# A change to a kernel

A Trainium2 kernel in raw Bass. Each change is traced through the code before it is run; then its result is given, and at the end why.

## The inputs

From the reference program:

~~~python
D_MODEL = 1024
BATCH = 1
SEQ = 256
DEPTH = 1
M_HEADS = 4
M_V_WIDTH = 2 * D_MODEL
M_QK_WIDTH = D_MODEL
M_DV = M_V_WIDTH // M_HEADS
M_DK = M_QK_WIDTH // M_HEADS
M_CHUNK = 128
CONV_K = 4
A_HEADS = D_MODEL // 128
A_DH = 64
A_QK_WIDTH = A_HEADS * 2 * A_DH
A_V_WIDTH = A_HEADS * 2 * A_DH
Q_BLOCK = 128
REL_BUCKETS = 32
REL_MAX_DIST = 128
EPS = 1e-6
SPLITS = (M_QK_WIDTH, M_QK_WIDTH, M_V_WIDTH, M_V_WIDTH, M_V_WIDTH, M_HEADS, M_HEADS,
          A_QK_WIDTH, A_QK_WIDTH, A_V_WIDTH, A_V_WIDTH, D_MODEL, D_MODEL)
N_IN = 3 * M_QK_WIDTH - M_QK_WIDTH + 3 * M_V_WIDTH + 2 * M_HEADS + 2 * A_QK_WIDTH + 2 * A_V_WIDTH + 2 * D_MODEL
GRID_W = 64
CTX_LEN = 256
CONV_WIDTH = D_MODEL // 2
RET_HEADS = 4
RET_HEAD_DIM = (D_MODEL - CONV_WIDTH) // RET_HEADS
RET_WIDTH = RET_HEADS * RET_HEAD_DIM
MIX_WIDTH = CONV_WIDTH + RET_WIDTH
RET_CHUNK = 128
ROPE_BASE = 10000.0
N_EXPERTS = 16
EC_CAPACITY_FACTOR = 2
D_EXPERT = 2 * D_MODEL
RMS_EPS = 1e-6
GN_EPS = 1e-6
def setup_inputs(seed=0):
    out = dict(first_inputs(seed))
    for name, value in second_inputs(seed + 1).items():
        if name != "x":
            out[name + "_2"] = value
    return out
def setup_inputs(seed=0):
    import zlib
    import numpy as np
    out = dict(_drawn_inputs(seed))
    spreads = {}
    factors = {'conv_b': 8.0,
     'lam_q1': 8.0,
     'lam_q2': 8.0,
     'anorm_g': 3.077,
     'post_ffn_g_2': 4.016,
     'conv_b_2': 3.101,
     'ret_norm_g_2': 2.87,
     'b_router_2': 8.0}
    for name, (base, spread) in spreads.items():
        noise = np.random.default_rng([zlib.crc32(name.encode()), seed]).standard_normal(out[name].shape)
        drawn = base * np.exp(spread * noise) if base else spread * noise
        out[name] = __import__('jax').numpy.asarray(drawn.astype(out[name].dtype))
    for name, factor in factors.items():
        out[name] = (out[name] * factor).astype(out[name].dtype)
    return out
~~~

## The kernel

This version passes the check below. Parts that the changes do not touch are left out, as marked.

~~~python
from contextlib import ExitStack
import math
import numpy as np
import concourse.bass as bass
from concourse import mybir
F32 = mybir.dt.float32
F32R = mybir.dt.float32r
ALU = mybir.AluOpType
ACT = mybir.ActivationFunctionType
AX = mybir.AxisListType.X
P = 128
T = 256
NT = T // P
D = 1024
KD = D // P
W = 512
MH, MDV, MDK = 4, 512, 256
AH, ADH = 8, 64
RH, RD = 4, 128
NBUCKET, MAXDIST = 32, 128
NE, CAP, DE = 16, 32, 2048
EPS = 1e-6
# ... lines 23 to 29 left out
ROWS, COLS, CONST, EARLY, LATE = {}, {}, {}, {}, {}
def _lay(table, *items):
    at = 0
# ... lines 33 to 104 left out
HALVES = []
def _halves():
    def add(name, kp, first, last, step):
        HALVES.append((SLOT[name], kp, first, last, step))
    for s, (name, *_) in enumerate(SLOTS):
        n = 8 if name in ("PM0", "PM1") else 4
        if name in ("WO0", "WP0"):
            other = SLOTS[s + 1][0]
            order = (0, 1, 2, 3) if name == "WO0" else (2, 3, 0, 1)
# ... lines 114 to 116 left out
        elif name not in ("WO1", "WP1"):
# ... lines 118 to 135 left out
    after = {}
# ... lines 137 to 144 left out
def _bank_uses():
# ... lines 146 to 152 left out
    misc = {4: [], 5: [], 6: [], 7: ["R0", "R1", "R2", "R3", "R4"]}
# ... lines 154 to 166 left out
    for h in range(MH):
        misc[4].append(f"HF{2 * h}")
        misc[5].append(f"HF{2 * h + 1}")
        if h == 3:
            break
    for q in range(4):
        misc[4 + q % 2].append(f"AF{q}")
    for q in range(4):
        misc[4 + q % 2].append(f"CF{q}")
    for q in range(4):
        misc[4 + q % 2].append(f"YF{q}")
    for q in range(4):
        misc[4 + q].append(f"XF{q}")
    for q in range(2):
        misc[4 + q].append(f"QF{q}")
    for q in range(2):
        misc[4 + q].append(f"KF{q}")
    for q in range(2):
        misc[6 + q].append(f"ST{q}")
    for h in range(RH):
        misc[4 + h % 2].append(f"RS{h}")
    for q in range(2):
        misc[6 + q].append(f"RV{q}")
    for q in range(2):
        misc[4 + q].append(f"RF{q}")
    for t in range(NT):
# ... lines 193 to 199 stand in the diff
BANK_USES = _bank_uses()
USE = {name: (b, i) for b, names in BANK_USES.items() for i, name in enumerate(names)}
WT_STEPS = ((34, 3), (36, 2), (36, 3), (37, 0))
NCH = 12
E_SLOTS = 9
E_ORDER = (66, "HT", 82, "ring2", "ring0", "WS0", "WS2", 50, 16)
class Order:
    def __init__(self, e, own):
        self.e, self.own, self.n, self.counts, self.behind = e, own, 0, {}, None
    def mark(self, to):
        if to is None:
            self.n += 1
            return self.own, self.n
# ... lines 213 to 216 left out
def build(nc, dram, out):
    ctx = ExitStack()
    with ctx:
        sems = {}
        def S(name):
            if name not in sems:
                sems[name] = ctx.enter_context(nc.semaphore(name))
            return sems[name]
        FULL = [S(f"full{b}") for b in range(8)]
        FREE = [S(f"free{b}") for b in range(8)]
        def full(name):
            return FULL[USE[name][0]], USE[name][1] + 1
        def free(name):
            return FREE[USE[name][0]], USE[name][1] + 1
        MEM_AT = 16512
        RING_AT, WS_AT, HT_AT, X_AT, ARENA_AT, KEEP_AT = 0, 32, 64, 80, 88, 200
# ... lines 233 to 242 left out
        def at(kb, *shape, dtype=F32):
            return buf(ARENA_AT + kb, *shape, dtype=dtype)
        kept = [0]
        def small(*shape, dtype=F32):
            n = int(np.prod(shape))
            v = buf(KEEP_AT + kept[0] / KB, *shape, dtype=dtype)
            kept[0] += (n + 7) // 8 * 8
            assert kept[0] <= 1998
            return v
        ps = ctx.enter_context(nc.psum_tensor("ps", [P, 8, W], F32))
# ... lines 253 to 256 left out
        HTH, HTL = buf(HT_AT, KD, T, dtype=F32R), buf(HT_AT + 8, KD, T, dtype=F32R)
        X = buf(X_AT, NT, D)
        const, cols = small(CONST["all"][1]), small(COLS["all"][1])
# ... lines 260 to 266 stand in the diff
        mx, sm = small(2, NT), small(2, NT)
# ... lines 268 to 277 stand in the diff
        def row(name):
            a, m = ROWS[name]
            return dram["rows"][a:a + m]
        ident, iota, causal = (part(const, CONST, n) for n in ("ident", "iota", "causal"))
# ... lines 282 to 286 left out
        XN, XJ = at(66, NT, D), at(74, NT, D)
        HS = [at(108 + 2 * i, W) for i in range(2)]
        QT, KT = at(0, KD, T), at(8, KD, T)
        HM = at(16, NT, 2 * D)
# ... lines 291 to 293 left out
        QAT, KAT, VAN, BIAS = at(50, AH, T), at(58, AH, T), at(66, NT, D), at(74, AH, T)
        BREV, HA = at(82, AH, T), at(82, NT, D)
# ... lines 296 to 301 left out
        brow, lam4 = at(102, 2 * T)[0:AH, :], at(104, 4 * ADH)
        ABIAS, AGAIN = at(108, W), at(110, W)
        SGM, SGA = at(0, NT, D), at(8, NT, D)
# ... lines 305 to 307 left out
        CXN, CJ = at(90, NT, D), at(98, D)
        CTH, CTL = at(66, KD, T, dtype=F32R), at(74, KD, T, dtype=F32R)
        GATE, FG, G1, SH2R = at(16, D), at(20, D), at(24, D), at(28, D)
        XJ2, X2N = at(8, NT, D), at(0, NT, D)
        late = at(32, LATE["all"][1])
        SC2R, GG2 = at(20, D), at(108, D)
# ... lines 314 to 318 left out
        SF, rg = at(43, 2, RH * RD), at(47, W)
        RP = [at(102 + 2 * i, NT, T) for i in range(2)]
        RY, RSQ = at(90, NT, W), at(94, NT, W)
        CVC, CVU, CVM = at(82, 4, T), at(86, 4, T), at(98, 4, T)
# ... lines 323 to 332 stand in the diff
        OPERAND = {"H": (HTH, HTL), "HM": (HMH, HML), "HA": (HAH, HAL), "Y": (YTH, YTL), "C": (CTH, CTL),
                   "H2": (HTH, HTL), "MIX": (MXH, MXL)}
        def operand_ready(kind, kp):
# ... lines 336 to 340 left out
        def half_done(g):
            s, kp, first, last, step = HALVES[g]
            return full(SLOTS[s][0] + "b") if last else (S("p_half"), HALF_COUNT[g])
# ... lines 344 to 361 left out
        def chunk_src(e_, c):
            if c < 8:
                w_ = dram["w_gate"] if c < 4 else dram["w_up"]
                return w_[e_, 256 * (c % 4):256 * (c % 4) + 256, :].rearrange("(p b) n -> p (b n)", b=2)
            return dram["w_down"][e_, 512 * (c - 8):512 * (c - 8) + 512, :].rearrange("(p b) n -> p (b n)", b=4)
        block = ctx.enter_context(nc.Block())
        @block.sync
        def _(e):
            e.dma_start(X, dram["x"].rearrange("(t p) d -> p t d", p=P)).then_inc(S("x_in"), 16)
# ... lines 371 to 387 left out
            ring_load(0)
            ada0(7)
            for i in range(1, len(LOADS)):
# ... lines 391 to 397 stand in the diff
            e.wait_ge(*full("CBb"))
            expert_load(1)
            e.wait_ge(*full("RF1"))
# ... lines 401 to 410 left out
            e.wait_ge(S("v_h2"), NT)
            expert_load(8)
            for c in range(E_SLOTS, NE * NCH):
# ... lines 414 to 420 stand in the diff
            def begin(name):
                b, i = USE[name]
                assert opened[b] == i, (name, opened[b], i)
                opened[b] += 1
                if i:
                    e.wait_ge(FREE[b], i)
                return b
            def mm(o, lhsT, rhs, start, stop):
                return e.matmul(o, lhsT, rhs, start=start, stop=stop, skip_group_check=True)
            def flip(o, i):
                k = i.shape[0]
                return e.transpose(o, i, ident[0:k, 0:k])
            def flip_pair(name, src, k):
                b = begin(name)
                for i in range(2):
                    for t in range(NT):
                        ins = flip(ps[:, b, i * T + t * P:i * T + (t + 1) * P], src[:, t, (k + i) * P:(k + i + 1) * P])
                ins.then_inc(FULL[b], 1)
            def half(g, ts):
                s, kp, first, last, step = HALVES[g]
# ... lines 441 to 444 left out
                if first and ts[0] == 0:
# ... lines 446 to 449 left out
                if kind == "N":
                    for t in ts:
# ... lines 452 to 457 left out
                        if last:
                            ins.then_inc(FULL[bank], 1)
                else:
                    for kk in range(2):
                        k = 2 * kp + kk
                        for j in range(4):
# ... lines 464 to 468 left out
                            if last and kk == 1 and j % 2 == 1:
                                ins.then_inc(FULL[bank], 1)
                if not last and ts[-1] == NT - 1:
                    ins.then_inc(S("p_half"), 1)
            def ada(a):
# ... lines 474 to 485 left out
                ins.then_inc(FULL[7] if a in ADA_LAST else S("p_ada"), 1)
            def gates():
# ... lines 488 to 494 left out
                ins.then_inc(FULL[6], 1)
            def gate_flips():
# ... lines 497 to 502 left out
                ins.then_inc(FULL[6], 1)
            def gate_rows(i):
# ... lines 505 to 508 left out
                ins.then_inc(FULL[b], 1)
            def bias_turn(j):
                b = begin(f"BT{j}")
                e.wait_ge(S("brev_in"), 16)
                mm(ps[:, b, :], part(early, EARLY, "mirror"), BREV[:, 2 * j:2 * j + 2, :].rearrange("p a b -> p (a b)"),
                   True, True).then_inc(FULL[b], 1)
            def mlstm_scores(h):
# ... lines 516 to 522 left out
                ins.then_inc(FULL[b], 1)
            def mlstm_values(h):
# ... lines 525 to 533 left out
                mm(ps[:, 4, 1:2], p[:, 2 * P:3 * P], ones[:, 0:1], False, True).then_inc(FULL[4], 1)
                mm(ps[:, 5, :], p[:, 0:P], v[0], True, True).then_inc(FULL[5], 1)
                mm(ps[:, 6, :], p[:, P:2 * P], v[0], True, False)
                mm(ps[:, 6, :], p[:, 2 * P:3 * P], v[1], False, True).then_inc(FULL[6], 1)
            def attn_scores(h):
# ... lines 539 to 546 left out
                for m in range(2):
                    r = slice(ADH * m, ADH * (m + 1))
                    mm(ps[:, 4 + m, T:T + P], QAT[r, h, 0:P], KAT[r, h, 0:P], True, True).then_inc(FULL[4 + m], 1)
            def attn_flips(h):
# ... lines 551 to 554 left out
                ins.then_inc(FULL[6], 1)
            def attn_values(h):
# ... lines 557 to 564 left out
                mm(ps[:, 6, P:T], aT[:, P:2 * P], v[1], False, True).then_inc(FULL[6], 1)
            def states(d):
# ... lines 567 to 574 left out
                ins.then_inc(FULL[b], 1)
            def ret_scores(h):
# ... lines 577 to 582 left out
                ins.then_inc(FULL[b], 1)
            def ret_values(h):
# ... lines 585 to 592 left out
                for nt in range(NT):
# ... lines 594 to 598 left out
                    if h == RH - 1:
                        ins.then_inc(FULL[6 + nt], 1)
# ... lines 601 to 610 left out
            ins.then_inc(FULL[7], 1)
# ... lines 612 to 615 left out
            ins.then_inc(FULL[6], 1)
            for g, ts in UNITS:
# ... lines 618 to 621 left out
                if (s, c) == (0, 0):
                    begin("BROW")
                    e.wait_ge(S("bias_in"), 32)
                    mm(ps[0:AH, 5, :], table[0:NBUCKET, :], part(early, EARLY, "onehot", NBUCKET), True, True).then_inc(FULL[5], 1)
# ... lines 626 to 648 left out
                if (s, c) == (21, 2):
# ... lines 650 to 653 left out
                    ins.then_inc(FULL[6], 1)
# ... lines 655 to 701 left out
                if (s, c) == (42, 2):
                    e.wait_ge(S("v_ry"), 1)
# ... lines 704 to 707 left out
            for t in range(NT):
                e.wait_ge(S("v_h2"), t + 1)
                for g in range(2):
                    b = begin(f"H2F{t}{g}")
                    for k in range(4):
                        ins = flip(ps[:, b, k * P:(k + 1) * P], H2[:, t, (4 * g + k) * P:(4 * g + k + 1) * P])
                    ins.then_inc(FULL[b], 1)
                b = begin(f"LG{t}")
                e.wait_ge(S("router_in"), 32)
                for g in range(2):
                    e.wait_ge(*free(f"H2F{t}{g}"))
# ... lines 719 to 737 stand in the diff
                for t in range(NT):
                    for j in range(4):
                        mm(ps[32 * j:32 * j + 32, 0, 0:T], ONE[:, t, :], H2[:, t, j * T:(j + 1) * T], t == 0, t == NT - 1)
                for t in range(NT):
                    ins = flip(ps[:, 1, t * P:(t + 1) * P], Z[:, t, :])
                ins.then_inc(S("p_gath"), 1)
                e.wait_ge(S("a_xs"), x + 1)
                for b in range(2):
                    ins = flip(ps[:, 0, T + b * P:T + (b + 1) * P], XS[:, b::2])
                ins.then_inc(S("p_xt"), 1)
                e.wait_ge(S("a_xt"), x + 1)
                for c in range(8):
# ... lines 750 to 754 left out
                    n = x * NCH + c
                    w = EW[n % E_SLOTS]
                    e.wait_ge(S(f"ew{n % E_SLOTS}"), 16 * (n // E_SLOTS + 1))
                    for b in range(2):
                        for n_ in range(4):
                            ins = mm(ps[32 * n_:32 * n_ + 32, 2 + c // 4, :], XT[:, b, 32 * j:32 * j + 32],
# ... lines 761 to 765 left out
                for b in range(4):
                    ins = flip(ps[:, 4, b * P:(b + 1) * P], HD[:, b::4])
                ins.then_inc(S("p_ht"), 1)
                e.wait_ge(S("a_ht"), x + 1)
                if x:
                    e.wait_ge(S("a_y"), x)
                for c in range(8, NCH):
# ... lines 773 to 780 stand in the diff
                                     w[:, b * D + nd * W:b * D + (nd + 1) * W], j == 0 and b < 2, j == 3 and b >= 2)
                    ins.then_inc(S("p_use"), 1)
# ... lines 783 to 794 stand in the diff
            order = Order(e, S("a_own"))
            def act(o, i, f, scale=1.0, bias=0.0, accum=None, to=None):
                if order.behind:
                    e.wait_ge(*order.behind)
                mark = order.mark(to)
                if accum is None:
                    e.activation(o, i, f, bias=bias, scale=scale).then_inc(mark[0], 1)
                else:
                    e.activation(o, i, f, bias=bias, scale=scale, accum_out=accum).then_inc(mark[0], 1)
                order.behind = mark
            def copy(o, i, to=None, scale=1.0):
                act(o, i, ACT.Copy, scale=scale, to=to)
            def hi(g):
# ... lines 808 to 813 left out
                copy(WHI[g % NWS], slot[:, 2 * (g % 2):2 * (g % 2) + 2, :], to=S("a_hi"))
            def modulate_hi(name, dst, gs, sh):
                q, b = int(name[2]), USE[name][0]
# ... lines 817 to 851 left out
            def conv_silu(name, dst, c0):
                for i in range(2):
                    e.wait_ge(*free(name + "ab"[i]))
                two = dst[:, c0 % KD:c0 % KD + 4, :].rearrange("p a b -> p (a b)")
                act(two, two, ACT.Silu, to=S("a_qk"))
            def gated(name, u0, func):
                for t in range(NT):
# ... lines 859 to 861 left out
                    if u >= 11:
                        last = u - 3
                        e.wait_ge(*((S("v_z"), last - 7) if last < 16 else (S("v_za"), last - 15)))
# ... lines 865 to 886 left out
            for g in range(NHALF):
# ... lines 888 to 1030 left out
                if (s, c) == (41, 2):
                    for t in range(NT):
                        e.wait_ge(*full(f"RV{t}"))
                        copy(RY[:, t, :], ps[:, 6 + t, :], to=free(f"RV{t}"))
                if (s, c) == (42, 0):
                    rows("G2", lambda t: GX[:, t, :], ACT.Silu)
# ... lines 1037 to 1039 left out
                if (s, c) == (43, 1):
                    for q in range(2):
                        e.wait_ge(*free("CB" + "ab"[q]))
                        copy(MXH[:, 2 * q:2 * q + 2, :], CVM[:, 2 * q:2 * q + 2, :], to=S("a_mixc"))
            def first_square(t, n):
                name = f"WP{n}" + "ab"[t]
                e.wait_ge(*full(name))
                act(MJ[n], ps[:, USE[name][0], :], ACT.Square, accum=msq[:, t, n:n + 1], to=S("a_msq"))
            def second_square(t):
                e.wait_ge(S("v_x2"), t + 1)
                act(H2[:, t, :], X[:, t, :], ACT.Square, accum=hsq[:, t:t + 1], to=S("a_hsq"))
            def h2_turned(t):
                for g in range(2):
                    n = f"H2F{t}{g}"
                    e.wait_ge(*full(n))
                    copy(H2T[:, 4 * g:4 * g + 4, t * P:(t + 1) * P], ps[:, USE[n][0], :].rearrange("p (k n) -> p k n", k=4), to=free(n))
# ... lines 1056 to 1061 stand in the diff
            second_square(0)
            first_square(1, 1)
            second_square(1)
            h2_turned(0)
# ... lines 1066 to 1071 stand in the diff
                e.wait_ge(S("p_xt"), x + 1)
                copy(XT.rearrange("p a b -> p (a b)"), ps[:, 0, T:2 * T], to=S("a_xt"))
                e.wait_ge(S("p_use"), x * NCH + 4)
                if x:
                    e.wait_ge(S("v_hd"), x)
                act(SG, ps[:, 2, :], ACT.Silu, to=S("a_sg"))
                e.wait_ge(S("p_ht"), x + 1)
                copy(HTT.rearrange("p a b -> p (a b)"), ps[:, 4, :], to=S("a_ht"))
                e.wait_ge(S("p_use"), (x + 1) * NCH)
                if x:
# ... lines 1082 to 1089 stand in the diff
            def tt(o, a, b, op, to=None):
                if order.behind:
                    e.wait_ge(*order.behind)
                mark = order.mark(to)
                e.tensor_tensor(o, a, b, op).then_inc(mark[0], 1)
                order.behind = mark
            def ts(o, a, s1, s2, op0, op1=None, to=None):
                if order.behind:
                    e.wait_ge(*order.behind)
                mark = order.mark(to)
                if op1 is None:
                    e.tensor_scalar(o, a, s1, None, op0).then_inc(mark[0], 1)
                else:
                    e.tensor_scalar(o, a, s1, s2, op0, op1).then_inc(mark[0], 1)
                order.behind = mark
            def stt(o, a, s, b, op0, op1, to=None):
                if order.behind:
                    e.wait_ge(*order.behind)
                mark = order.mark(to)
                e.scalar_tensor_tensor(out=o, in0=a, scalar=s, in1=b, op0=op0, op1=op1).then_inc(mark[0], 1)
                order.behind = mark
            def recip(o, a, to=None):
                if order.behind:
                    e.wait_ge(*order.behind)
                mark = order.mark(to)
                e.reciprocal(o, a).then_inc(mark[0], 1)
                order.behind = mark
            def copy(o, a, to=None):
                if order.behind:
                    e.wait_ge(*order.behind)
                mark = order.mark(to)
                e.tensor_copy(o, a).then_inc(mark[0], 1)
                order.behind = mark
            def reduce(o, a, op, to=None):
                if order.behind:
                    e.wait_ge(*order.behind)
# ... lines 1126 to 1128 left out
            def scan(o, a, b, op):
                if order.behind:
                    e.wait_ge(*order.behind)
# ... lines 1132 to 1140 left out
            def modulate(name, gs, sh):
                q, b = int(name[2]), USE[name][0]
                e.wait_ge(*full(name))
                for i in range(2):
                    k = 2 * q + i
                    ts(HS[1][:, i * T:(i + 1) * T], ps[:, b, i * T:(i + 1) * T], gs[:, k:k + 1], sh[:, k:k + 1], ALU.mult, ALU.add,
# ... lines 1147 to 1153 left out
            def turned_lo(name, dst, hi, k):
                b = USE[name][0]
# ... lines 1156 to 1160 left out
            def scaled_lo(name, dst, hi, k, g):
                b = USE[name][0]
                e.wait_ge(*full(name))
                turned[0] += 2
                e.wait_ge(S("a_turn"), turned[0])
# ... lines 1166 to 1173 stand in the diff
            def logs_rest(o, x, t1, t2, i):
                if i == 0:
                    ts(t2, t1, 2.0, None, ALU.add)
                    recip(t2, t2)
                if i == 1:
                    tt(t1, t1, t2, ALU.mult)
                    tt(t2, t1, t1, ALU.mult)
                    ts(o, t2, 1.0 / 15, None, ALU.mult)
                    stt(o, o, 1.0 / 13, t2, ALU.add, ALU.mult)
                if i == 2:
                    for n in (11, 9, 7, 5, 3):
                        stt(o, o, 1.0 / n, t2, ALU.add, ALU.mult)
            def logs_last(o, x, t1, to=None):
                stt(o, o, 1.0, t1, ALU.add, ALU.mult)
                ts(o, o, 2.0, None, ALU.mult)
                stt(o, x, 0.0, o, ALU.min, ALU.subtract, to=to)
            call = cols[:, 0:3 * KD]
            e.wait_ge(S("a_cst"), 1)
            ts(cst, cst, 1.0, None, ALU.add)
            recip(cst, cst)
            tt(cst, cst, call, ALU.mult, to=S("v_cst"))
            copy(crep, cst[:, 0:KD].unsqueeze(2).broadcast_to([P, KD, 32]))
            copy(crep2[:, :, 0:16], cst[:, KD:2 * KD].unsqueeze(2).broadcast_to([P, KD, 16]))
            copy(crep2[:, :, 16:32], cst[:, 2 * KD:3 * KD].unsqueeze(2).broadcast_to([P, KD, 16]), to=S("v_crep"))
# ... lines 1198 to 1304 left out
            for g in range(NHALF):
# ... lines 1306 to 1350 left out
                if 8 <= s < 12 and c == 1:
                    h = s - 8
                    e.wait_ge(*full(f"SC{h}"))
                    stt(PT[h % 2], ps[:, 4, 0:3 * P], MDK ** -0.5, ET[:, h, :], ALU.mult, ALU.mult, to=free(f"SC{h}"))
                if 8 <= s < 12 and c == 3:
                    mlstm_head(s - 8)
                if (s, c) == (9, 0):
                    e.wait_ge(*full("R1"))
                    copy(MODT[0], ps[:, 7, :], to=free("R1"))
# ... lines 1360 to 1365 left out
                if (s, c) == (21, 3):
                    e.wait_ge(*full("R1F"))
                    v = ps[:, 6, :].rearrange("p (b n j) -> p n b j", b=4, n=4)
                    for pick, sh, gs in ((0, SH2, GS2), (16, SHC, GSC)):
# ... lines 1370 to 1373 left out
                        stt(gs, gs, 1.0, part(cols, COLS, "pre_mix_g"), ALU.add, ALU.mult,
                            to=None if pick == 0 else free("R1F"))
                if 12 <= s < 20 and c == 2:
                    attn_logits(s - 12)
                if 13 <= s < 21 and c == 0:
# ... lines 1379 to 1385 stand in the diff
                    ha = HA[:, t, :].rearrange("p (h e) -> p h e", h=AH)
                    tt(ha, ha, assq[:, t * AH:(t + 1) * AH].unsqueeze(2).broadcast_to([P, AH, 2 * ADH]), ALU.mult)
                if 19 <= s < 23 and c == 0:
                    n = s - 19
                    for t in range(NT):
                        u = 2 * n + t
                        e.wait_ge(*free(f"O{n}" + "ab"[t]))
                        hm = HM[:, t, n * W:(n + 1) * W]
# ... lines 1394 to 1400 stand in the diff
                        e.wait_ge(S("g_pow"), 3)
                    for t in range(NT):
                        u = 8 + 2 * n + t
                        e.wait_ge(*free(f"Z{n}" + "ab"[t]))
                        hm = HM[:, t, n * W:(n + 1) * W]
                        stt(hm, hm, hssq[:, NT * n + t:NT * n + t + 1], TA[u % 3], ALU.mult, ALU.mult, to=S("v_z"))
                if s in (27, 28) and c == 0:
                    n = s - 27
                    for t in range(NT):
                        u = 16 + 2 * n + t
                        e.wait_ge(*free(f"ZA{n}" + "ab"[t]))
# ... lines 1412 to 1442 left out
                if (s, c) in ((33, 2), (34, 0)):
# ... lines 1444 to 1446 left out
                    for t in range(NT):
                        name = f"WO{n}" + "ab"[t]
                        e.wait_ge(*full(name))
                        x = X[:, t, n * W:(n + 1) * W]
                        tt(TA[t], ps[:, USE[name][0], :], GATE[:, n * W:(n + 1) * W], ALU.mult, to=free(name))
                        tt(x, x, TA[t], ALU.add, to=S("v_x") if n else None)
                if (s, c) == (34, 0):
                    e.wait_ge(S("fg_in"), 16)
                    for t in range(NT):
                        e.wait_ge(S("a_x"), t + 1)
                        rstd(4 + t, xsq[:, 0, t:t + 1], D)
                        stt(X[:, t, :], X[:, t, :], xsq[:, 0, t:t + 1], FG, ALU.mult, ALU.mult, to=S("v_x"))
                if (s, c) == (34, 1):
                    for t in range(NT):
                        e.wait_ge(S("a_x"), NT + t + 1)
                        rstd(6 + t, xsq[:, 1, t:t + 1], D)
# ... lines 1463 to 1469 stand in the diff
                        ts(CXN[:, t, :], CXN[:, t, :], csq[:, t:t + 1], None, ALU.mult, to=S("v_cx"))
                if s == 30 and c or (s, c) == (31, 0):
                    q = c - 1 if s == 30 else 3
# ... lines 1473 to 1479 left out
                if (s, c) in WT_STEPS:
# ... lines 1481 to 1483 left out
                    ts(WT[:, h, :], part(late, LATE, "ahead"), lgs[:, h:h + 1], None, ALU.mult)
                    stt(WT[:, h, :], part(late, LATE, "behind"), lgs[:, RH + h:RH + h + 1], WT[:, h, :], ALU.mult, ALU.add,
# ... lines 1486 to 1524 left out
                if (s, c) == (41, 0):
                    for n in ("CCa", "CCb"):
                        e.wait_ge(*free(n))
                    for i in range(2):
                        n = "CX" + "ab"[i]
                        e.wait_ge(*full(n))
                        tt(CVU[:, 2 * i:2 * i + 2, :].rearrange("p a b -> p (a b)"), ps[:, USE[n][0], :],
                           CVC[:, 2 * i:2 * i + 2, :].rearrange("p a b -> p (a b)"), ALU.mult, to=free(n))
                if (s, c) == (41, 3):
                    for t in range(NT):
                        e.wait_ge(*free(f"RV{t}"))
                    reduce(gmean, RY4, ALU.add)
                    ts(gmean, gmean, 1.0 / RD, None, ALU.mult)
                    tt(RY4, RY4, gmean.unsqueeze(2).broadcast_to([P, NT * RH, RD]), ALU.subtract)
# ... lines 1539 to 1545 stand in the diff
                    tt(RY4, RY4, gsq.unsqueeze(2).broadcast_to([P, NT * RH, RD]), ALU.mult)
                    tt(RY, RY, rg.unsqueeze(1).broadcast_to([P, NT, W]), ALU.mult)
                    for n in ("G2a", "G2b"):
                        e.wait_ge(*free(n))
                    tt(RY, RY, GX, ALU.mult, to=S("v_ry"))
# ... lines 1551 to 1553 left out
                if (s, c) in ((42, 2), (42, 3)):
                    e.wait_ge(S("a_cv"), 4)
                    for i in (2 * c - 4, 2 * c - 3):
                        o = CVM[:, i, :].rearrange("p (r w) -> p r w", w=GRID_W)
                        u = CVU[:, i, :].rearrange("p (r w) -> p r w", w=GRID_W)
                        stt(o[:, :, 1:], u[:, :, :-1], w2[:, 0, i:i + 1], o[:, :, 1:], ALU.mult, ALU.add)
                        stt(o[:, :, :-1], u[:, :, 1:], w2[:, 2, i:i + 1], o[:, :, :-1], ALU.mult, ALU.add,
                            to=S("v_conv") if i == 3 else None)
                if (s, c) == (43, 0):
                    for i in range(2):
                        n = "CB" + "ab"[i]
                        e.wait_ge(*full(n))
                        v = CVM[:, 2 * i:2 * i + 2, :].rearrange("p a b -> p (a b)")
                        tt(v, v, ps[:, USE[n][0], :], ALU.mult, to=free(n))
                if (s, c) == (43, 1):
                    for i in range(2):
                        e.wait_ge(S("a_mixc"), i + 1)
# ... lines 1571 to 1585 stand in the diff
                tt(H2[:, t, :], H2[:, t, :], SH2R, ALU.add, to=S("v_h2"))
            def logits(t):
                a_, r_ = aff[:, t, :], rmax[:, t:t + 1]
# ... lines 1589 to 1591 left out
                tt(a_, ps[:, 4 + t, 0:NE], brt, ALU.add, to=free(f"LG{t}"))
                reduce(r_, a_, ALU.max)
                ts(a_, a_, r_, None, ALU.subtract, to=S("v_lmax"))
            def affinities(t):
# ... lines 1596 to 1634 stand in the diff
                    e.wait_ge(S("p_sc1"), x)
                e.tensor_copy(GT[0:64, 0, :], ps[0:64, 1, 0:T])
                e.tensor_copy(GT[64:128, 1, :], ps[64:128, 1, 0:T]).then_inc(S("v_gt"), 1)
                e.wait_ge(S("a_sg"), x + 1)
                e.wait_ge(S("p_use"), x * NCH + 8)
# ... lines 1640 to 1645 stand in the diff
                    if x == 0:
                        e.tensor_copy(a_, ps[:, 6:8, :]).then_inc(S(f"v_acc{t}"), 1)
# ... lines 1648 to 1674 stand in the diff
            e.wait_ge(S("g_wif"), 1)
            for j in range(2):
                load(wif[:, :, 32 * j:32 * j + MH], dram["w_in"][:, IM + j * MH:IM + (j + 1) * MH].rearrange("(k p) n -> p k n", p=P), "few_in")
            power(1, csq)
            load(early, dram["early"], "bias_in")
            load(table[0:NBUCKET, :], dram["rel_bias"], "bias_in")
            load(wr, dram["w_router"].rearrange("(k p) n -> p k n", p=P), "router_in")
            load(brt, row("b_router").partition_broadcast(P), "router_in")
            toep = dram["toeplitz"]
            e.wait_ge(*free("BROW"))
            load(toep.rearrange("(h j) -> h j", h=AH), brow, "toep_in")
            e.wait_ge(S("toep_in"), 16)
            load(BREV, bass.AP(toep.tensor, 0, [[1, P], [2 * T, AH], [1, T]]), "brev_in")
            e.wait_ge(*free("XT3"))
            load(ABIAS[0:64, :], dram["ada_bias"][0:64, 0:W], "abias_in")
# ... lines 1690 to 1693 left out
            load(ABIAS, dram["ada_bias"][:, W:2 * W], "abias_in")
            load(AGAIN, dram["ada_gain"][:, 0:W], "again_in")
            rows_out(MODT[1], 2, 0)
            e.wait_ge(*full(f"ML1_{MH - 1}"))
            load(late, dram["late"], "late_in")
            e.wait_ge(*full(f"FL{AH - 1}"))
            load(CXN, dram["ctx"].rearrange("(t p) d -> p t d", p=P), "cx_in")
            e.wait_ge(S("v_modt"), 1)
            load(ABIAS, dram["ada_bias"][:, 2 * W:3 * W], "abias_in")
            load(AGAIN, dram["ada_gain"][:, W:2 * W], "again_in")
            rows_out(MODT[2], 4, D)
            power(2, assq)
            power(3, hssq)
            power(4, csq)
            e.wait_ge(S("v_modt"), 2)
            rows_out(MODT[0], 4, 3 * D)
            e.wait_ge(*full("PA1b"))
            e.wait_ge(S("mods"), 160)
            for i, (o, name) in enumerate(((GATE, "gate_in"), (G1, "mix_in"), (SH2R, "mix_in"))):
                load(o, dram["mods"][i * D:(i + 1) * D].partition_broadcast(P), name)
            load(FG, row("final_g").partition_broadcast(P), "fg_in")
            load(rg, row("ret_norm_g").partition_broadcast(P), "rg_in")
            for i in range(2):
                for t in range(NT):
                    power(5 + 2 * i + t, xsq[:, i, t:t + 1])
            e.wait_ge(S("v_x2n"), NT)
            load(SC2R, dram["mods"][3 * D:4 * D].partition_broadcast(P), "mix_in")
            e.wait_ge(S("v_mod"), 12)
            load(GG2, dram["mods"][4 * D:5 * D].partition_broadcast(P), "mix_in")
# ... lines 1723 to 1737 stand in the diff
        v = np.asarray(v)
        v = v.reshape(-1, P)
        return v.T
    b1, b2 = a["b_ada"].reshape(-1), a["b_ada_2"].reshape(-1)
    pack = {
        "c": col(a["c"]), "c_2": col(a["c_2"]), "c_ctx": col(a["c_ctx_2"]), "b_sh": col(b1[0:D]), "b_sc": col(b1[D:2 * D]),
        "b_sh_2": col(b2[0:D]), "b_sc_2": col(b2[D:2 * D]), "conv_w": col(a["conv_w"]),
# ... lines 1745 to 1760 left out
    ada_bias = np.concatenate([groups(b1[2 * D:2 * D + W], b1[2 * D + W:3 * D], none, none),
# ... lines 1762 to 1786 left out
~~~

## The check

Each version is built for the chip and then run in the instruction-level simulator with its race detector on. The run must end, and the outputs must be finite and agree with the reference within bounds. A version can fail by a data race, a semaphore race, a deadlock, NaN or inf, wrong values, a read of memory that it has not written, or a refusal by the build. The simulator fills memory that was never written with NaN and refuses most reads of bytes that still belong to an earlier tile.

## Change 1, to the kernel above

~~~diff
--- before.py
+++ after.py
@@ -193,7 +193,6 @@
         misc[6] += [f"H2F{t}0"]
         misc[7] += [f"H2F{t}1"]
         misc[4 + t] += [f"LG{t}"]
-    misc[5].append("AFF")
     for b in misc:
         uses[b] += misc[b]
     return uses
@@ -260,7 +259,7 @@
         wr = small(KD, NE)
         brt, table, lg, lgs, lt1, lt2 = small(NE), small(AH), small(2 * RH), small(2 * RH), small(2 * RH), small(2 * RH)
         cst, crep, crep2 = small(3 * KD), small(KD, 32), small(KD, 32)
-        gate_pow, ones = small(16), small(2)
+        gate_pow, warm, ones = small(16), small(2), small(2)
         SH, GS, SH2, GS2, SHC, GSC, ag = (small(KD) for _ in range(7))
         lamv = small(2)
         ccol, emcol, den = small(NT, MH), small(NT, MH), small(2, NT)
@@ -268,10 +267,10 @@
         hssq, assq, csq = small(NT * MH), small(NT * AH), small(NT)
         xsq, gmean, gsq = small(2, NT), small(NT * RH), small(NT * RH)
         wfb = small(2, NT, RH)
-        msq, hsq, mrs, osq = small(NT, 2), small(NT), small(NT), small(NT)
+        msq, hsq, mrs, osq = small(NT, 2), small(NT), small(NT), small(NT, 2)
         aff, rmax = small(NT, NE), small(NT)
         ONE = small(NT, CAP)
-        own, over, same, rank = small(NT), small(NT), small(NT), small(NT)
+        over, same, rank = small(NT), small(NT), small(NT)
         def part(v, table_, name, rows=P):
             s, n = table_[name]
             return v[0:rows, s:s + n]
@@ -323,10 +322,10 @@
         MXH, MXL = at(50, KD, T, dtype=F32R), at(58, KD, T, dtype=F32R)
         M, H2, MJ = at(0, NT, D), at(8, NT, D), [at(102 + 2 * i, W) for i in range(2)]
         H2T = at(34, KD, T)
-        ACC, OUTT = at(0, NT, D), at(34, NT, D)
-        junk = at(34, 4, T)
-        GT, affT, one_row = at(42, 2, T), at(44, T)[0:NE, :], at(45, T)[0:NE, :]
-        Z, XS, XT, onesr = at(46, NT, P // 1), at(47, T), at(48, 2, P), at(49, P)
+        ACC, FG2 = at(0, NT, D), at(8, NT, D)
+        junk, FJ = at(34, 4, T), [at(38 + 2 * i, W) for i in range(2)]
+        GT, AFFR = at(42, 2, T), at(44, NT, P)
+        Z, XS, XT = at(46, NT, P), at(47, T), at(48, 2, P)
         SG, HD, HTT, YS = at(98, W), at(100, W), at(102, 4, P), at(104, W)
         E_AT = {"HT": HT_AT, "ring0": RING_AT, "ring2": RING_AT + 16, "WS0": WS_AT, "WS2": WS_AT + 16}
         EW = [buf(E_AT[w] if w in E_AT else ARENA_AT + w, 4096) for w in E_ORDER]
@@ -391,7 +390,12 @@
                 ring_load(i)
             def expert_load(c):
                 i = c % E_SLOTS
-                e.dma_start(EW[i], chunk_src(c // NCH, c % NCH)).then_inc(S(f"ew{i}"), 16)
+                if c < NE * NCH - 1:
+                    e.dma_start(EW[i], chunk_src(c // NCH, c % NCH)).then_inc(S(f"ew{i}"), 16)
+                else:
+                    for b in range(4):
+                        bs = slice(b * D, (b + 1) * D)
+                        e.dma_start(EW[i][:, bs], chunk_src(NE - 1, NCH - 1)[:, bs]).then_inc(S(f"last{b}"), 16)
             e.wait_ge(*full("RV1"))
             e.wait_ge(*free("QF1"))
             expert_load(0)
@@ -414,7 +418,11 @@
                 e.wait_ge(S("p_use"), c - E_SLOTS + 1)
                 expert_load(c)
             for t in range(NT):
-                e.wait_ge(S(f"out{t}"), 16)
+                for n in range(2):
+                    e.wait_ge(S("v_out"), 2 * t + n + 1)
+                    ns = slice(n * W, (n + 1) * W)
+                    e.dma_start(out[t * P:(t + 1) * P, ns], FG2[:, t, ns]).then_inc(S("out"), 16)
+            e.wait_ge(S("out"), 2 * NT * 16)
         @block.tensor
         def _(e):
             opened = {b: 0 for b in range(8)}
@@ -719,19 +727,15 @@
                 for k in range(KD):
                     ins = mm(ps[:, b, 0:NE], H2T[:, k, t * P:(t + 1) * P], wr[:, k, :], k == 0, k == KD - 1)
                 ins.then_inc(FULL[b], 1)
-            begin("AFF")
-            e.wait_ge(S("v_aff"), NT)
-            for t in range(NT):
-                ins = flip(ps[0:NE, 5, t * P:(t + 1) * P], aff[:, t, :])
-            ins.then_inc(FULL[5], 1)
             for b in range(8):
                 e.wait_ge(FREE[b], len(BANK_USES[b]))
-            e.wait_ge(S("g_work"), 2)
             for x in range(NE):
                 e.wait_ge(S("v_sel"), x + 1)
                 if x:
                     e.wait_ge(S("v_gt"), x)
-                mm(ps[:, 1, T:2 * T], onesr[0:NE, :], one_row, True, True).then_inc(S("p_row"), 1)
+                for t in range(NT):
+                    ins = flip(ps[:, 1, T + t * P:T + (t + 1) * P], AFFR[:, t, :])
+                ins.then_inc(S("p_row"), 1)
                 e.wait_ge(S("v_one"), x + 1)
                 if x:
                     e.wait_ge(S("a_xt"), x)
@@ -773,8 +777,11 @@
                     j = c - 8
                     n = x * NCH + c
                     w = EW[n % E_SLOTS]
-                    e.wait_ge(S(f"ew{n % E_SLOTS}"), 16 * (n // E_SLOTS + 1))
+                    if n < NE * NCH - 1:
+                        e.wait_ge(S(f"ew{n % E_SLOTS}"), 16 * (n // E_SLOTS + 1))
                     for b in range(4):
+                        if n == NE * NCH - 1:
+                            e.wait_ge(S(f"last{b}"), 16)
                         for nd in range(2):
                             g = 2 * nd + b % 2
                             ins = mm(ps[32 * g:32 * g + 32, 5, :], HTT[:, b, 32 * j:32 * j + 32],
@@ -783,12 +790,15 @@
                 e.wait_ge(S("a_y"), x + 1)
                 e.wait_ge(S("v_gt"), x + 1)
                 for t in range(NT):
-                    if t == 1:
+                    b0 = 2 if t == 1 and x == NE - 1 else 6
+                    if t == 1 and x < NE - 1:
                         e.wait_ge(S("v_acc0"), x + 1)
-                    elif x:
+                    if t == 0 and x:
                         e.wait_ge(S("v_acc1"), x)
                     for nd in range(2):
-                        ins = mm(ps[:, 6 + nd, :], GT[:, nd, t * P:(t + 1) * P], YS, True, True)
+                        ins = mm(ps[:, b0 + nd, :], GT[:, nd, t * P:(t + 1) * P], YS, True, True)
+                        if x == NE - 1 and nd == 0:
+                            ins.then_inc(S("p_last"), 1)
                     ins.then_inc(S(f"p_sc{t}"), 1)
         @block.scalar
         def _(e):
@@ -1056,6 +1066,7 @@
             def softmax_exp(t):
                 e.wait_ge(S("v_lmax"), t + 1)
                 act(aff[:, t, :], aff[:, t, :], ACT.Exp, accum=rmax[:, t:t + 1], to=S("a_aff"))
+            act(warm[:, 0:1], warm[:, 0:1], ACT.Exp)
             first_square(0, 0)
             first_square(0, 1)
             first_square(1, 0)
@@ -1066,6 +1077,7 @@
             h2_turned(1)
             softmax_exp(0)
             softmax_exp(1)
+            act(warm[:, 0:1], warm[:, 0:1], ACT.Silu)
             for x in range(NE):
                 e.wait_ge(S("p_gath"), x + 1)
                 copy(XS, ps[:, 0, 0:T], to=S("a_xs"))
@@ -1082,8 +1094,9 @@
                     e.wait_ge(S("p_sc1"), x)
                 copy(YS, ps[:, 5, :], to=S("a_y"))
             for t in range(NT):
-                e.wait_ge(S(f"v_acc{t}"), NE)
-                act(OUTT[:, t, :], ACC[:, t, :], ACT.Square, accum=osq[:, t:t + 1], to=S("a_osq"))
+                for n in range(2):
+                    e.wait_ge(S("v_last"), 2 * t + n + 1)
+                    act(FJ[n], ACC[:, t, n * W:(n + 1) * W], ACT.Square, accum=osq[:, t, n:n + 1], to=S("a_osq"))
         @block.vector
         def _(e):
             order = Order(e, S("v_own"))
@@ -1166,8 +1179,10 @@
                 for i in range(2):
                     stt(dst[:, k + i, :], ps[:, b, i * T:(i + 1) * T], g[:, k + i:k + i + 1], hi[:, k + i, :].bitcast(F32),
                         ALU.mult, ALU.subtract, to=free(name) if i else None)
+            def mean(v, width):
+                ts(v, v, 1.0 / width, EPS, ALU.mult, ALU.add, to=S("v_pow"))
             def rstd(n, v, width):
-                ts(v, v, 1.0 / width, EPS, ALU.mult, ALU.add, to=S("v_pow"))
+                mean(v, width)
                 e.wait_ge(S("g_pow"), n + 1)
             def logs_first(x, t1, to):
                 stt(t1, x, -1.0, x, ALU.mult, ALU.max, to=to)
@@ -1379,7 +1394,7 @@
                     attn_maps(s - 13)
                 if (s, c) == (22, 0):
                     e.wait_ge(*free(f"AV{AH - 1}"))
-                    ts(assq, assq, 1.0 / (2 * ADH), EPS, ALU.mult, ALU.add, to=S("v_pow"))
+                    mean(assq, 2 * ADH)
                 if s in (23, 24) and c == 3:
                     e.wait_ge(S("g_pow"), 2)
                     t = s - 23
@@ -1394,7 +1409,7 @@
                         tt(hm, hm, TA[u % 3], ALU.mult, to=S("v_og"))
                 if (s, c) == (22, 2):
                     e.wait_ge(S("a_hssq"), 2 * MH)
-                    ts(hssq, hssq, 1.0 / MDV, EPS, ALU.mult, ALU.add, to=S("v_pow"))
+                    mean(hssq, MDV)
                 if 23 <= s < 27 and c == 0:
                     n = s - 23
                     if n == 0:
@@ -1463,7 +1478,7 @@
                         ts(X2N[:, t, :], X[:, t, :], xsq[:, 1, t:t + 1], None, ALU.mult, to=S("v_x2n"))
                 if (s, c) == (25, 1):
                     e.wait_ge(S("a_xsq"), 2 * NT)
-                    ts(csq, csq, 1.0 / D, EPS, ALU.mult, ALU.add, to=S("v_pow"))
+                    mean(csq, D)
                 if (s, c) == (26, 3):
                     e.wait_ge(S("g_pow"), 4)
                     for t in range(NT):
@@ -1539,7 +1554,7 @@
                 if (s, c) == (42, 0):
                     tt(RSQ4, RY4, RY4, ALU.mult)
                     reduce(gsq, RSQ4, ALU.add)
-                    ts(gsq, gsq, 1.0 / RD, EPS, ALU.mult, ALU.add, to=S("v_pow"))
+                    mean(gsq, RD)
                 if (s, c) == (42, 1):
                     e.wait_ge(S("rg_in"), 16)
                     e.wait_ge(S("g_pow"), 9)
@@ -1571,15 +1586,18 @@
                         tt(MXL[:, 2 * i:2 * i + 2, :], CVM[:, 2 * i:2 * i + 2, :], MXH[:, 2 * i:2 * i + 2, :].bitcast(F32),
                            ALU.subtract, to=S("v_mixc"))
             e.wait_ge(S("mix_in"), 64)
+            def gained(t, n):
+                name = f"WP{n}" + "ab"[t]
+                e.wait_ge(S("a_msq"), 2 * t + n + 1)
+                ns = slice(n * W, (n + 1) * W)
+                tt(M[:, t, ns], ps[:, USE[name][0], :], G1[:, ns], ALU.mult, to=free(name))
             def residual(t):
-                e.wait_ge(S("a_msq"), (2, 4)[t])
-                v, h = mrs[:, t:t + 1], hsq[:, t:t + 1]
+                v = mrs[:, t:t + 1]
                 tt(v, msq[:, t, 0:1], msq[:, t, 1:2], ALU.add)
                 rstd(9 + 2 * t, v, D)
-                for n in range(2):
-                    name = f"WP{n}" + "ab"[t]
-                    stt(M[:, t, n * W:(n + 1) * W], ps[:, USE[name][0], :], v, G1[:, n * W:(n + 1) * W], ALU.mult, ALU.mult, to=free(name))
-                tt(X[:, t, :], X[:, t, :], M[:, t, :], ALU.add, to=S("v_x2"))
+                stt(X[:, t, :], M[:, t, :], v, X[:, t, :], ALU.mult, ALU.add, to=S("v_x2"))
+            def normed(t):
+                h = hsq[:, t:t + 1]
                 e.wait_ge(S("a_hsq"), t + 1)
                 rstd(10 + 2 * t, h, D)
                 stt(H2[:, t, :], X[:, t, :], h, SC2R, ALU.mult, ALU.mult)
@@ -1596,39 +1614,40 @@
                 a_, r_ = aff[:, t, :], rmax[:, t:t + 1]
                 e.wait_ge(S("a_aff"), t + 1)
                 recip(r_, r_)
-                ts(a_, a_, r_, None, ALU.mult, to=S("v_aff"))
-            for t in range(NT):
-                residual(t)
+                ts(a_, a_, r_, None, ALU.mult)
+            gained(0, 0)
+            gained(0, 1)
+            residual(0)
+            gained(1, 0)
+            normed(0)
+            gained(1, 1)
+            residual(1)
+            normed(1)
             for t in range(NT):
                 logits(t)
                 affinities(t)
-            e.wait_ge(*full("AFF"))
-            copy(affT, ps[0:NE, 5, 0:T], to=free("AFF"))
             before = part(late, LATE, "before").rearrange("p (t s) -> p t s", t=NT)
-            e.wait_ge(S("g_work"), 2)
+            e.wait_ge(S("g_work"), 1)
             for x in range(NE):
                 if x:
                     e.wait_ge(S("p_row"), x)
-                ts(one_row, affT, ident[0:NE, x:x + 1], None, ALU.mult, to=S("v_sel"))
+                copy(AFFR, aff[:, :, x:x + 1].broadcast_to([P, NT, P]), to=S("v_sel"))
                 e.wait_ge(S("p_row"), x + 1)
                 if x:
                     e.wait_ge(S("p_gath"), x)
                 row_ = ps[:, 1, T:2 * T]
                 for t in range(NT):
-                    e.scalar_tensor_tensor(out=junk[:, t, 0:P], in0=row_[:, t * P:(t + 1) * P], scalar=1.0, in1=ident,
-                                           op0=ALU.mult, op1=ALU.mult, accum_out=own[:, t:t + 1]).then_inc(S("v_r0"), 1)
-                e.wait_ge(S("v_r0"), NT * (x + 1))
-                for t in range(NT):
-                    e.tensor_scalar(junk[:, t, :], row_, own[:, t:t + 1], 0.0, ALU.is_gt, ALU.add,
+                    own = aff[:, t, x:x + 1]
+                    e.tensor_scalar(junk[:, t, :], row_, own, 0.0, ALU.is_gt, ALU.add,
                                     accum_out=over[:, t:t + 1]).then_inc(S("v_r1"), 1)
-                    e.scalar_tensor_tensor(out=junk[:, 2 + t, :], in0=row_, scalar=own[:, t:t + 1], in1=before[:, t, :],
+                    e.scalar_tensor_tensor(out=junk[:, 2 + t, :], in0=row_, scalar=own, in1=before[:, t, :],
                                            op0=ALU.is_equal, op1=ALU.mult, accum_out=same[:, t:t + 1]).then_inc(S("v_r1"), 1)
                 e.wait_ge(S("v_r1"), 2 * NT * (x + 1))
                 e.tensor_tensor(rank, over, same, ALU.add).then_inc(S("v_r2"), 1)
                 e.wait_ge(S("v_r2"), x + 1)
                 for t in range(NT):
                     e.tensor_scalar(ONE[:, t, :], iota[:, 0:CAP], rank[:, t:t + 1], None, ALU.is_equal)
-                    ins = e.tensor_scalar(Z[:, t, :], iota, rank[:, t:t + 1], own[:, t:t + 1], ALU.is_equal, ALU.mult)
+                    ins = e.tensor_scalar(Z[:, t, :], iota, rank[:, t:t + 1], aff[:, t, x:x + 1], ALU.is_equal, ALU.mult)
                 ins.then_inc(S("v_one"), 1)
                 e.wait_ge(S("p_gath"), x + 1)
                 if x:
@@ -1640,6 +1659,8 @@
                 if x:
                     e.wait_ge(S("p_ht"), x)
                 e.tensor_tensor(HD, SG, ps[:, 3, :], ALU.mult).then_inc(S("v_hd"), 1)
+                if x == NE - 1:
+                    break
                 for t in range(NT):
                     e.wait_ge(S(f"p_sc{t}"), x + 1)
                     a_ = ACC[:, t, :].rearrange("p (n w) -> p n w", n=2)
@@ -1648,27 +1669,39 @@
                     else:
                         e.wait_ge(S(f"v_acc{t}"), x)
                         e.tensor_tensor(a_, a_, ps[:, 6:8, :], ALU.add).then_inc(S(f"v_acc{t}"), 1)
-            order.behind = (S("v_acc1"), NE)
-            e.wait_ge(S("v_acc0"), NE)
+            order.behind = (S("v_acc1"), NE - 1)
+            e.wait_ge(S("v_acc0"), NE - 1)
             for t in range(NT):
-                e.wait_ge(S("a_osq"), t + 1)
-                v = osq[:, t:t + 1]
+                for n in range(2):
+                    if n == 0:
+                        e.wait_ge(S("p_last"), t + 1)
+                    else:
+                        e.wait_ge(S(f"p_sc{t}"), NE)
+                    a_ = ACC[:, t, n * W:(n + 1) * W]
+                    tt(a_, a_, ps[:, (6, 2)[t] + n, :], ALU.add, to=S("v_last"))
+            for t in range(NT):
+                v = osq[:, t, 0:1]
+                tt(FG2[:, t, :], ACC[:, t, :], GG2, ALU.mult)
+                e.wait_ge(S("a_osq"), 2 * t + 2)
+                tt(v, v, osq[:, t, 1:2], ALU.add)
                 rstd(13 + t, v, D)
-                stt(OUTT[:, t, :], ACC[:, t, :], v, GG2, ALU.mult, ALU.mult)
-                tt(OUTT[:, t, :], OUTT[:, t, :], X[:, t, :], ALU.add, to=S("v_out"))
+                for n in range(2):
+                    ns = slice(n * W, (n + 1) * W)
+                    stt(FG2[:, t, ns], FG2[:, t, ns], v, X[:, t, ns], ALU.mult, ALU.add, to=S("v_out"))
         @block.gpsimd
         def _(e):
-            done = [0]
+            def load(o, i, name):
+                e.dma_start(o, i).then_inc(S(name), 16)
             def power(n, v):
                 e.wait_ge(S("v_pow"), n)
-                if done[0]:
-                    e.wait_ge(S("g_own"), done[0])
+                if n > 1:
+                    e.wait_ge(S("g_pow"), n - 1)
+                else:
+                    e.wait_ge(S("g_set"), 3)
                 e.tensor_tensor(v, v, gate_pow[:, 0:v.shape[1]], ALU.pow).then_inc(S("g_pow"), 1)
-            def load(o, i, name):
-                e.dma_start(o, i).then_inc(S(name), 16)
-            e.memset(gate_pow, -0.5).then_inc(S("g_own"), 1)
-            e.memset(ones, 1.0).then_inc(S("g_own"), 1)
-            done[0] = 2
+            e.memset(gate_pow, -0.5).then_inc(S("g_set"), 1)
+            e.memset(ones, 1.0).then_inc(S("g_set"), 1)
+            e.memset(warm, 0.0).then_inc(S("g_set"), 1)
             load(lg, row("decay").partition_broadcast(P), "few_in")
             load(lam4, row("lam").partition_broadcast(P), "few_in")
             e.memset(wif, 0.0).then_inc(S("g_wif"), 1)
@@ -1723,15 +1756,11 @@
             power(9, gsq)
             e.wait_ge(*full("RV1"))
             e.memset(GT, 0.0).then_inc(S("g_work"), 1)
-            e.wait_ge(S("v_ry"), 1)
-            e.memset(onesr, 1.0).then_inc(S("g_work"), 1)
             for t in range(NT):
                 power(10 + 2 * t, mrs[:, t:t + 1])
                 power(11 + 2 * t, hsq[:, t:t + 1])
             for t in range(NT):
-                power(14 + t, osq[:, t:t + 1])
-                e.wait_ge(S("v_out"), t + 1)
-                load(out[t * P:(t + 1) * P, :], OUTT[:, t, :], f"out{t}")
+                power(14 + t, osq[:, t, 0:1])
 def arrange(inputs):
     a = {k: np.asarray(v) for k, v in inputs.items()}
     def col(v):
~~~

### Trace

1. Hunks in order.
 - Bank list: "AFF" leaves bank 5.
 - `small`: `warm` is added, `own` is removed, `osq` becomes [NT,2].
 - Arena: `OUTT`, `affT`, `one_row` and `onesr` go. `FG2` is at 8 KiB, `FJ` at 38 and 40, `AFFR` at 44.
 - Sync: chunk 191 is split into four DMAs on `last0..3`; the output goes out in four DMAs on `out`, gated by `v_out`.
 - PE: the AFF flips and the `g_work` wait go; the row is made by two flips of `AFFR`; the last chunk waits on `last{b}`; the last scatter of t=1 uses banks 2 and 3; `p_last` is new.
 - ACT: two `warm` activations; half-row squares gated by `v_last`.
 - DVE: `mean`; `gained`/`residual`/`normed`; own values read from `aff`; a break at x=15; a new tail.
 - Pool: `g_set` replaces `g_own`, `power` is chained on `g_pow`, and the `onesr` memset goes.

2. `small` space. `warm` takes 2 floats rounded to 8, and the removed `own` was 2 rounded to 8. `osq` goes from 2 to 4, both rounded to 8. `kept[0]` ends unchanged, so its assertion holds.

3. Arena overlaps. `FG2` covers 8..16 KiB, exactly H2. H2 is read by PE in every gather. The first write is `tt(FG2[:, t, :], ...)` after the loop, and DVE passed `p_gath` ≥ 16 in x=15, so the last H2 read is over. `FJ` covers 38..42, above `junk` (34..38) and below `GT` (42..44). It lies on H2T, whose last readers are the LG matmuls; ACT reaches `v_last` only after DVE consumed LG. `AFFR` is 256 floats, 44..45, below `Z` at 46. It lies on `SF` (43..47), and DVE waited on the RV frees at (41,3), long before the first copy. EW slots start at 16, 50, 66 and 82 and touch none of these.

4. AFF removal. Before the loop over the experts PE runs `e.wait_ge(FREE[b], len(BANK_USES[b]))` for each bank. Bank 5 loses one use, one `begin`, one FULL increment and one `to=free("AFF")` together. Its last use becomes LG1, freed in `logits(1)`. `v_aff` loses both its increment and its wait. The counts agree.

5. The row. `copy(AFFR, aff[:, :, x:x+1].broadcast_to([P, NT, P]), to=S("v_sel"))` gives AFFR[p,t,j] = aff[p,t,x]. The flip writes ps[i,1,T+tP+p] = aff[p,t,x], so every partition holds all 256 values. At x=0 `order.behind` is the last `affinities` write, so `aff` is complete. At x=7 the copy waits `p_row` ≥ 7, so the seventh flips have read AFFR. PE waits `v_sel` ≥ 8 and `v_gt` ≥ 7; the latter covers the DVE reads of bank 1, and earlier `row_` reads precede `v_one`, which PE waited on. At x=15 the waits are 16 and 15. Bank 1 holds only transposes, so no open sum is cleared.

6. Could own values from `aff` differ from the transposed row and break `is_gt`/`is_equal`? Previously own came from the row's own diagonal, so self-comparison was automatic. The Trainium skill's PSUM page says transposes write the input dtype uncast; fp32 values therefore arrive unchanged and a token equals itself. `aff` is not written inside the loop. The removed `v_r0` wait also covered the first `junk` writes, which no longer exist; `junk` rewrites in x+1 follow the `v_r1` wait of x, and `over`/`same` rewrites follow `v_r2`. Ranks stay consistent.

7. Is `warm` read before its memset? The only writer before ACT's first read is Pool's third memset, counted in `g_set`, and ACT has no direct wait. `power(1)` waits `g_set` ≥ 3 before `g_pow` 1. DVE waits `g_pow` ≥ 9 at (42,1), then frees CBa/CBb at (43,0). ACT waits `free("CB...")` at (43,1), before the first `act(warm...)`. A chain of semaphores orders them. The second activation follows ACT's `order.behind`. `ones` for PE: its memset precedes `power(1)`'s wait, and PE's `bias_in` wait needs loads issued after that. Whether a left-out line still waits on `g_own` cannot be seen; none of the printed lines does.

8. `power` numbering. DVE sends mean 10 in `residual(0)`, 11 in `normed(0)`, 12 and 13 for t=1. Pool does 10 mrs0, 11 hsq0, 12 mrs1, 13 hsq1, then 14 and 15 on `osq[:, t, 0:1]`. `rstd(9)` waits 10 and `rstd(14)` waits 15. `n > 1` waits the preceding `g_pow`, which Pool itself reached. No cycle.

9. Residual order. ACT issues squares (0,0), (0,1), (1,0), second(0), (1,1), second(1), so `a_msq` runs 1, 2, 3, 4 in that order. `gained(t,n)` waits 2t+n+1, matching, and ACT's read of the bank is finished before DVE reads it. Deadlock question: `gained(1,0)` needs only the third square, which precedes second(0); `normed(0)` needs `a_hsq` 1, fed by `v_x2` 1 from `residual(0)`; the fourth square waits on PE and stands behind second(0), which needs only that same `v_x2` 1. `free` marks keep the order WP0a, WP1a, WP0b, WP1b as before. The value (psum·G1)·v + X is the same product. `M` writes at 0..8 follow `a_msq`, hence the PE matmuls, and in-order PE completion covers the earlier X2N flips. `G1` is covered by `mix_in` 64.

10. Last chunk. 191 mod 9 = 2. All earlier users of slot 2 count on `ew2`; only n=191 skips it, and PE waits `last{b}` ≥ 16 before using columns b·D..(b+1)·D. Each `last{b}` has one DMA. Sync waits `p_use` ≥ 183, so chunk 182 was consumed. The slices are [128,1024] on both sides.

11. Last scatter. At x=15, t=0 waits `v_acc1` ≥ 15, which DVE reaches at x=14 before its break. Then t=1 writes banks 2 and 3 without `v_acc0`. Could ACT or DVE still be reading there? Bank 2's Silu gives `a_sg`, which DVE waits on before reading bank 3 for HD; `a_y` ≥ 16, which PE waits on, lies after Silu in ACT's chain. HD's write must end before its flips; that wait is in lines left out (761 to 765), which the change does not touch, and HD is needed there as an operand. So banks 2 and 3 are quiet.

12. Tail reads. `p_last` is 1 after (t=0, nd=0) and 2 after (t=1, nd=0); `p_sc{t}` is 16 after nd=1. DVE reads bank (6,2)[t]+n: 6 while PE may write 7, then 7, 2 and 3. Each bank has a completed write before its read. ACC additions wait on `v_acc0` and `v_acc1` ≥ 15, giving all 16 experts.

13. Final norm. `v_last` runs 1..4; ACT writes `osq[:, t, n]` and `a_osq` 1..4. DVE waits 2 and then 4, sums halves, takes mean over D, and forms ACC·GG2·v + X. ACT and DVE only read ACC together. FJ reuse at t=1 follows ACT's own chain. `v_out` reaches 4; sync waits 1, 2, 3, 4 and finally `out` ≥ 64, the full sum of four DMAs. Every FG2 half is written before its DMA.

14. Weighing. No printed line yields a race, cycle or wrong value. The riskiest new access is the last scatter into banks 2 and 3 without `v_acc0`; `e.wait_ge(S("a_y"), x + 1)` with the HD chain closes it. The unseen uses of `g_own` are the remaining doubt. A pass is forecast.

Verdict before the run: it passes the check (chance of passing: 88 in 100).

### Result

The version passed the check. It also gave the right result on a Trainium2 chip.

## Why change 1 passed

A near version read memory that it had not written, or went out of bounds:

~~~text
RuntimeError: Attempt to read data for sbuf tensor b182_230 (id: 187) accessed memory that's potentially conflicting with
  - b169_217 (line 236, 
~~~

From that version to this one:

~~~diff
--- before.py
+++ after.py
@@ -324,5 +324,5 @@
         H2T = at(34, KD, T)
         ACC, FG2 = at(0, NT, D), at(8, NT, D)
-        junk = at(34, 4, T)
+        junk, FJ = at(34, 4, T), [at(38 + 2 * i, W) for i in range(2)]
         GT, AFFR = at(42, 2, T), at(44, NT, P)
         Z, XS, XT = at(46, NT, P), at(47, T), at(48, 2, P)
@@ -1097,5 +1097,5 @@
                 for n in range(2):
                     e.wait_ge(S("v_last"), 2 * t + n + 1)
-                    act(MJ[n], ACC[:, t, n * W:(n + 1) * W], ACT.Square, accum=osq[:, t, n:n + 1], to=S("a_osq"))
+                    act(FJ[n], ACC[:, t, n * W:(n + 1) * W], ACT.Square, accum=osq[:, t, n:n + 1], to=S("a_osq"))
         @block.vector
         def _(e):
~~~

The tightest place is the overlap of ACT's final squares with the last scatter. At x=15, PE runs the t=1 matmuls without waiting on `v_acc0`, and both read `YS` at 104..106 KiB. ACT squares half n=1 of t=0 once `v_last` reaches 2. That needs only `p_sc0` at 16 and DVE's add, so nothing makes ACT wait for the t=1 reads of `YS`.

The passing version sends the unused square output to `FJ`, `[at(38 + 2 * i, W) for i in range(2)]`, at 38..42 KiB. That is above `junk` (34..38), below `GT` (42), and on old `H2T` bytes whose readers have finished.

The near version wrote `MJ[n]`. `MJ[1]` is 104..106, exactly `YS`; `MJ[0]` is 102..104, exactly `HTT`. The message refuses a read of b182_230 over b169_217. The numbers are 13 apart, which fits both `MJ[0]` with `HTT` and `MJ[1]` with `YS` by order of creation. Likely it is `YS`, because the last `HTT` reads precede `a_y`, which comes before any scatter.

The rule, from the check's text and the message, is that the simulator refuses most reads that find their bytes held by another tensor. The code supplies the overlap.

The trace in hindsight. The forecast was right. Step 3 decided it: it placed `FJ` at 38..42 KiB over dead `H2T`. It never asked why the final squares, which wrote `OUTT` before, could not go to `MJ`, and step 11 checked banks 2 and 3 but not the bytes of `YS` that the unwaited t=1 scatter still reads.

One false phrase, in step 13: "ACT and DVE only read `ACC` together". While ACT squares one half, DVE may add into the next; the halves are disjoint, so the conclusion stands.

Step 7 left open an unseen wait on `g_own`, and step 11 rested on left-out lines for the HD wait. The pass shows that neither broke this run.

To carry over. When a change removes a wait so that one engine's last reads overlap another engine's new tail work, check the byte range of every scratch output in that tail, unused ones included, against the operands still being read.
